# A change to a kernel

A Trainium2 kernel in raw Bass. Each change is traced through the code before it is run; then its result is given, and at the end why.

## The inputs

From the reference program:

~~~python
D_MODEL = 1024
BATCH = 1
SEQ = 256
DEPTH = 1
MEM_LEN = 256
EPS = 1e-6
DA_HEADS = 4
DA_QK_DIM = 64
DA_V_DIM = 2 * DA_QK_DIM
DA_WIDTH = DA_HEADS * DA_V_DIM
QK_WIDTH = DA_HEADS * 2 * DA_QK_DIM
POOL_WINDOWS = (2, 4, 8, 16)
POOL_GROUPS = len(POOL_WINDOWS)
POOL_WIDTH = D_MODEL - DA_WIDTH
POOL_GROUP_DIM = POOL_WIDTH // POOL_GROUPS
MIX_WIDTH = DA_WIDTH + POOL_WIDTH
IN_WIDTH = 2 * QK_WIDTH + DA_WIDTH + POOL_WIDTH
ROPE_THETA = 500000.0
ROPE_DIM = DA_QK_DIM // 4
BLOCK_Q = 128
X_HEADS = 4
X_HEAD_DIM = D_MODEL // X_HEADS
D_FF = -(-(8 * D_MODEL) // (3 * 256)) * 256
DEPTH_2 = 2
RET_HEADS = 4
RET_DK = 128
RET_DV = 128
RET_CHUNK = 128
ROPE_BASE = 10000.0
NSA_HEADS = 8
NSA_KV_GROUPS = 2
NSA_HPG = NSA_HEADS // NSA_KV_GROUPS
NSA_HD = 64
CMP_BLOCK = 32
CMP_STRIDE = 16
SLC_BLOCK = 64
N_SELECT = 8
FORCED_LOCAL = 2
FORCE_BONUS = 1.0e4
WINDOW = 512
Q_BLOCK = 128
HGRN_HEADS = 8
HGRN_DK = D_MODEL // HGRN_HEADS
HGRN_DV = D_MODEL // HGRN_HEADS
HGRN_CHUNK = 64
def setup_inputs(seed=0):
    out = dict(first_inputs(seed))
    for name, value in second_inputs(seed + 1).items():
        if name != "x":
            out[name + "_2"] = value
    return out
def setup_inputs(seed=0):
    import zlib
    import numpy as np
    out = dict(_drawn_inputs(seed))
    spreads = {}
    factors = {'lambda_k1': 2.851,
     'lambda_q2': 3.004,
     'g_subln': 4.361,
     'g_mix_post': 3.166,
     'g_x_pre': 3.662,
     'g_x_post': 11.748,
     'g_ffn_pre': 9.649,
     'g_ffn_post': 20.283,
     'cmp_pos_k_2': 33.501,
     'cmp_w1_k_2': 3.064,
     'cmp_w2_k_2': 2.983,
     'cmp_pos_v_2': 18.45,
     'hgrn_norm_g_2': 67.453,
     'norm_mix_g_2': 2.974,
     'norm_ffn_g_2': 7.033}
    for name, (base, spread) in spreads.items():
        noise = np.random.default_rng([zlib.crc32(name.encode()), seed]).standard_normal(out[name].shape)
        drawn = base * np.exp(spread * noise) if base else spread * noise
        out[name] = __import__('jax').numpy.asarray(drawn.astype(out[name].dtype))
    for name, factor in factors.items():
        out[name] = (out[name] * factor).astype(out[name].dtype)
    return out
~~~

## The kernel

This version passes the check below. Parts that the changes do not touch are left out, as marked.

~~~python
import math
from contextlib import ExitStack
import numpy as np
import concourse.bass as bass
from concourse import mybir
ALU = mybir.AluOpType
ACT = mybir.ActivationFunctionType
AX = mybir.AxisListType.X
F32 = mybir.dt.float32
F32R = mybir.dt.float32r
I32 = mybir.dt.int32
P = 128
D = 1024
S = 256
NT = S // P
KT = D // P
# ... lines 17 to 19 left out
FF = 2816
FT = FF // P
UNIT = 2048
RING = 4
# ... lines 24 to 29 left out
GU, DN = 2 * (FF // 256), FF // 256
PHASES = [("in", 8), ("kv", 5), ("out", 2), ("kv5", 1), ("out2", 2), ("kv6", 2), ("xq", 4), ("xo", 4), ("gu0", GU), ("dn0", DN),
          ("ev", 14), ("eo", 4), ("gu1", GU), ("dn1", DN), ("od", 16), ("oo", 4),
          ("gu2", GU), ("dn2", DN)]
BASE = {}
# ... lines 35 to 44 left out
N_OF = dict(PHASES, out=4)
LATE_UNIT = {5: BASE["kv5"], 6: BASE["kv6"], 7: BASE["kv6"] + 1}
def sum_at(ph, j):
    return BASE["out2"] + j - 2 if ph == "out" and j >= 2 else BASE[ph] + j
# ... lines 49 to 54 left out
POW_COL = {}
# ... lines 56 to 85 left out
def build(nc, stream, x_in, mem_in, pos_in, gains_in, rows_in, consts_in, poolm_in, wpool_in, retm_in,
# ... lines 87 to 89 left out
    def sem(name):
        if name not in sems:
            sems[name] = ctx.enter_context(nc.semaphore(name))
        return sems[name]
    def sb(stack, name, shape, dt=F32):
        return stack.enter_context(nc.sbuf_tensor("s_" + name, shape, dt))
    with ctx:
        raw = sb(ctx, "raw", [P, RING, UNIT])
        whi = sb(ctx, "whi", [P, RING, UNIT], F32R)
        wlo = sb(ctx, "wlo", [P, RING, UNIT], F32R)
        xn = sb(ctx, "xn", [P, NT, D])
# ... lines 101 to 103 left out
        xTh, xTl = x2[:, :, 0:S], x2[:, :, S:2 * S]
# ... lines 105 to 118 left out
        def gain(name, k=0):
            a, _ = GAIN[name]
            return gains[:, a + k:a + k + 1]
        ident = const("ident")
# ... lines 123 to 150 left out
        hTh = sb(f_, "hTh", [P, FT, S], F32R)
        hTl = sb(f_, "hTl", [P, FT, S], F32R)
# ... lines 153 to 206 left out
        GT = ctx.enter_context(nc.psum_tensor("GT", [P, 4, 512], F32))
        DD = ctx.enter_context(nc.psum_tensor("D", [P, 4, 512], F32))
        G, TB = [GT[:, i, :] for i in range(2)], [GT[:, 2 + i, :] for i in range(2)]
        DB = [DD[:, i, :] for i in range(4)]
        hi_ready, lo_ready, unit_done = sem("hi_ready"), sem("lo_ready"), sem("unit_done")
# ... lines 212 to 214 left out
        NORMS = [("g_mix_pre", "x0", None), ("g_mem", "mem", None), ("g_x_pre", "x1", 1),
# ... lines 216 to 228 left out
        def pow_at(name):
            return POWS.index(name)
        banks = {f"{k}{i}": b[i] for k, b in (("G", G), ("D", DB), ("T", TB)) for i in range(len(b))}
        def sum_banks(ph):
            return [banks[k] for k in SUMS[ph]]
        def norm_banks(n):
            if n == 2:
                return [DB[2], DB[3], TB[0], TB[1]]
            ph = {3: "xo", 4: "dn0", 5: "eo", 6: "dn1", 7: "oo"}.get(n)
            return DB if ph is None else [b for k, b in banks.items() if k not in SUMS[ph]]
        def late_kv_bank(j):
            return {5: TB[0], 6: DB[0], 7: DB[1]}[j]
        def wait_sum(eng, ph, c):
            if c < 3:
                eng.wait_ge(sem("sum_done"), 3 * list(SUMS).index(ph) + c + 1)
            else:
                eng.wait_ge(unit_done, sum_at(ph, N_OF[ph] - 1) + 1)
# ... lines 246 to 256 left out
        def _(sp):
            for t in range(NT):
                sp.dma_start(xn[:, t, :], x_in[t * P:(t + 1) * P, :]).then_inc(sem(f"x_in{t}"), 16)
# ... lines 260 to 274 left out
            for c, ready in ((0, "out_scaled"), (1, "out_scaled"), (3, "last_scaled")):
                sp.wait_ge(sem(ready), c + 1 if c < 3 else 1)
# ... lines 277 to 280 left out
        def _(pool):
# ... lines 282 to 287 left out
            def load_row(r, version):
                pool.wait_ge(sem("x_part"), 4 * version)
# ... lines 290 to 331 left out
            pool.wait_ge(sem("x_part"), 4 * 5)
# ... lines 333 to 341 left out
        def _(act):
            def split(u, i=None):
                if u >= N_UNITS:
                    return
                k = 0 if i is None else i
                act.wait_ge(landed[u % RING], k * 16 + 16 * (u // RING + (u % RING > 0)))
                if u >= RING:
                    act.wait_ge(unit_done, k * RING + (u - RING + 1))
                n = KT * NG_COLS if u == NG_UNIT else UNIT
                nc.scalar.activation(whi[:, u % RING, 0:n], raw[:, u % RING, 0:n], ACT.Copy)\
                    .then_inc(hi_ready, 1)
            def norm_squares(n, src, scratch, version=None, parts=range(4)):
                for c in parts:
                    if version is not None:
                        act.wait_ge(sem("x_part"), 4 * (version - 1) + c + 1)
                    if n == 0 and c % 2 == 0:
# ... lines 358 to 363 stand in the diff
                        act.wait_ge(sem("norm_tr"), 4 * n + kt // 2 + 1)
                    nc.scalar.activation(dst[:, kt, :], halves(norm_banks(n)[kt // 2][:])[:, kt % 2, :], ACT.Copy,
                                         scale=gain(NORMS[n][0], kt)).then_inc(sem("norm_hi"), 1)
            def rb_copy(n):
                act.wait_ge(sem("rb_spread"), n - 2)
# ... lines 369 to 375 stand in the diff
                split(last + RING)
            def evac_rows(u, dst, col, func=ACT.Copy):
                act.wait_ge(unit_done, u + 1)
                for t in range(NT):
                    ins = nc.scalar.activation(dst[:, t, :], halves(G[bank(u)][:])[:, t, :], func,
                                               scale=col[:, t:t + 1])
                ins.then_inc(bank_read[bank(u)], 1)
            def evac(u, dst, func=ACT.Copy, scale=1.0):
                act.wait_ge(unit_done, u + 1)
                nc.scalar.activation(dst, halves(G[bank(u)][:]), func, scale=scale)\
                    .then_inc(bank_read[bank(u)], 1)
            def rope_raw(j, u, buf, which):
                act.wait_ge(unit_done, u + 1)
                if j >= 2:
                    act.wait_ge(sem("rope_done" + which), j - 1)
                w = 32 if which == "_a" else 64
                for dst in range(0, P, w):
# ... lines 393 to 400 stand in the diff
                        act.wait_ge(sem("up_scale"), 1)
                        scale = up_scale[:, c // 2:c // 2 + 1]
                    nc.scalar.activation(chunk(y, c), sum_banks(ph)[c][:], ACT.Square, scale=scale,
                                         accum_out=ss[:, 24 + c:25 + c]).then_inc(sem("post_sq"), 1)
            def sum_splits(ph):
                for j in range(N_OF[ph] - 2):
                    split(BASE[ph] + j + RING)
            def mlp(f):
                u0, p0 = BASE[f"gu{f}"], f * (GU // 2)
                def pair(q, i=None):
                    k = 0 if i is None else i
                    act.wait_ge(sem("gate_sum"), k * 2 + (p0 + q + 1))
# ... lines 413 to 415 left out
                    act.wait_ge(sem("h_made"), k * 2 + (p0 + q + 1))
                    dst = hTh[:, 2 * q:2 * q + 2, :] if i is None else hTh[:, bass.ds(i * 4 + 2 * q, 2), :]
                    nc.scalar.activation(dst, halves(hb[:, q % 2, :]), ACT.Copy).then_inc(sem("h_hi"), 1)
# ... lines 419 to 430 left out
            for i in range(4):
                norm_hi(0, xTh, (2 * i, 2 * i + 1))
                act.wait_ge(sem(f"first_in{i}"), 16)
                nc.scalar.activation(whi[:, 0, 512 * i:512 * i + 512], raw[:, 0, 512 * i:512 * i + 512],
                                     ACT.Copy).then_inc(sem("first_hi") if i < 3 else hi_ready, 1)
# ... lines 436 to 438 left out
            def evac_scaled(u, dst):
                act.wait_ge(unit_done, u + 1)
                act.wait_ge(rstd_ready, pow_at("x0.1") + 1)
                for t in range(NT):
                    ins = nc.scalar.activation(dst[:, t, :], halves(G[bank(u)][:])[:, t, :], ACT.Copy,
                                               scale=rstd[:, POW_COL[f"x0.{t}"]])
# ... lines 445 to 465 left out
            for gp in range(2):
                act.wait_ge(sem("pooled"), gp + 1)
                nc.scalar.activation(sm[:, gp, :, :], halves(TB[gp][:]), ACT.Copy).then_inc(sem("pooled_out"), 1)
            rope_raw(3, u0 + 7, qraw, "_a")
            for g in range(4):
                if g % 2 == 0:
                    act.wait_ge(sem("pool_mix"), g // 2 + 1)
                nc.scalar.activation(xTh[:, 4 + g, :], halves(DB[2 + g // 2][:])[:, g % 2, :], ACT.Copy,
                                     scale=gain("pool_scale", g)).then_inc(sem("pool_hi"), 1)
# ... lines 475 to 477 left out
            def exps(s):
                kend = P * (s % 2 + 1)
                act.wait_ge(sem("da_max"), s + 1)
                for m in range(2):
                    ins = nc.scalar.activation(sm[:, s % 2, m, 0:kend], sm[:, s % 2, m, 0:kend], ACT.Exp,
                                               bias=small[:, 8 + 2 * (s % 2) + m:9 + 2 * (s % 2) + m],
                                               scale=0.125,
# ... lines 485 to 492 left out
            def late_kv_evac(j):
                act.wait_ge(unit_done, LATE_UNIT[j] + 1)
# ... lines 495 to 500 left out
            for h in range(4):
                kv_evac(h + 1)
                for s in (2 * h, 2 * h + 1):
# ... lines 504 to 507 left out
                    nc.scalar.activation(aT[:, s % 2, 0:n], TB[s % 2][:, 0:n], ACT.Copy).then_inc(sem("aT"), 1)
# ... lines 509 to 517 left out
            for hp in range(2):
                act.wait_ge(sem("da_T"), hp + 1)
                nc.scalar.activation(xTh[:, 2 * hp:2 * hp + 2, :], halves(DB[hp][:]), ACT.Copy,
                                     scale=small[:, 20:21]).then_inc(sem("da_hi"), 1)
# ... lines 522 to 533 left out
            def x_exp(h):
                act.wait_ge(sem("x_max"), h + 1)
                for t in range(NT):
                    ins = nc.scalar.activation(px[:, h % 2, t, :], halves(DB[h % 2][:])[:, t, :], ACT.Exp,
                                               bias=small[:, 24 + 2 * (h % 2) + t:25 + 2 * (h % 2) + t],
                                               scale=xq_scale[:, t:t + 1],
# ... lines 540 to 547 left out
            def x_hi(h):
                act.wait_ge(sem("x_out"), h + 1)
                nc.scalar.activation(xTh[:, 2 * h:2 * h + 2, :], halves(DB[2 + h % 2][:]), ACT.Copy)\
# ... lines 551 to 564 left out
            x_hi(0)
            x_exp(3)
            x_T(2)
            x_hi(1)
            x_T(3)
# ... lines 570 to 579 stand in the diff
            for j in range(2):
                split(u0 + j + RING)
            act.wait_ge(bank_read[bank(u0 + 2)], bank_reads(u0 + 3)[bank(u0 + 2)])
            for half in range(2):
                for g in range(2):
                    ins = nc.scalar.activation(kc2[64 * half:64 * half + 64, :, g, :],
                                               halves(braw[64 * g:64 * g + 64, 0, :]), ACT.Copy)
# ... lines 587 to 589 left out
            for half in range(2):
                for g in range(2):
                    ins = nc.scalar.activation(ksT[64 * half:64 * half + 64, :, g, :],
                                               halves(braw[64 * g:64 * g + 64, 1, :]), ACT.Copy)
            ins.then_inc(sem("ks_out"), 1)
            split(u0 + 3 + RING)
            act.wait_ge(unit_done, u0 + 6)
            for t in range(NT):
                nc.scalar.activation(gat[:, t, :], G[t][:, 256:256 + NG_COLS], ACT.Sigmoid, scale=e0[:, t:t + 1])\
                    .then_inc(sem("gates_open"), 1)
            for t in range(NT):
                nc.scalar.activation(vsw[:, t, :], G[t][:, 0:256], ACT.Copy, scale=e0[:, t:t + 1])\
# ... lines 602 to 641 left out
            nc.scalar.activation(pc[:], pc[:], ACT.Exp, scale=0.125).then_inc(sem("cmp_exp"), 1)
# ... lines 643 to 703 left out
            def hg_hi(b):
                act.wait_ge(sem("hg_T"), b + 1)
                dst = ah if b < 2 else xTh
                nc.scalar.activation(dst[:, 2 * b:2 * b + 2, :], halves(DB[b][:]), ACT.Copy,
                                     scale=gain("hgrn")).then_inc(sem("hg_hi"), 1)
# ... lines 709 to 741 left out
        def _(dve):
# ... lines 743 to 747 left out
            def split(u, i=None):
                if u >= N_UNITS:
                    return
                k = 0 if i is None else i
                dve.wait_ge(hi_ready, k * RING + (u + 1))
                n = KT * NG_COLS if u == NG_UNIT else UNIT
                nc.vector.tensor_tensor(wlo[:, u % RING, 0:n], raw[:, u % RING, 0:n],
                                        whi[:, u % RING, 0:n], ALU.subtract).then_inc(lo_ready, 1)
# ... lines 756 to 761 left out
                    .then_inc(ms_ready, 1)
            def norm_mean(n, name, t):
                dve.wait_ge(sem("norm_sq"), 4 * n + 2 * t + 2 if n else 4)
                tile_mean(name, t, 16)
            def mem_scaled(t):
# ... lines 767 to 772 stand in the diff
                        dve.wait_ge(sem("norm_hi"), KT * n + kt + 2)
                    nc.vector.scalar_tensor_tensor(
                        dst_l[:, kt, :], halves(norm_banks(n)[kt // 2][:])[:, kt % 2, :], gain(NORMS[n][0], kt),
                        dst_h[:, kt, :], ALU.mult, ALU.subtract).then_inc(sem("xT_ready"), 1)
            def scaled_rstd(dst, name, factor):
                dve.wait_ge(rstd_ready, pow_at(name + ".1") + 1)
                return nc.vector.tensor_scalar(dst, rstd[:, POW_COL[name + ".0"].start:POW_COL[name + ".1"].stop],
# ... lines 780 to 786 stand in the diff
                if between is not None:
                    between()
                split(last + RING)
            def evac_scaled(u, dst, src=None):
                dve.wait_ge(unit_done, u + 1)
                nc.vector.tensor_tensor(dst, halves((G[bank(u)] if src is None else src)[:]), same_rows(rb[:], 2),
                                        ALU.mult)\
                    .then_inc(bank_read[bank(u)], 1)
            def rope_turn(j, dst, buf, which):
                dve.wait_ge(sem("rope_raw" + which), j + 1)
                sin = sinT if which == "_a" else rsin
                link(nc.vector.tensor_tensor(halves(buf[:, j % 2, :]), halves(buf[:, j % 2, :]),
                                             same_rows(sin[:], 2), ALU.mult))
                nc.vector.tensor_tensor(dst, dst, halves(buf[:, j % 2, :]), ALU.add)\
                    .then_inc(sem("rope_done" + which), 1)
            def rope_cos(j, u, dst, which):
                dve.wait_ge(sem("rope_raw" + which), j + 1)
# ... lines 804 to 810 stand in the diff
                    dve.wait_ge(sem("post_sq"), 4 * k0 + c + 1)
                    if ph == "dn0":
                        ins = nc.vector.scalar_tensor_tensor(chunk(y, c), o[c][:], rstd[:, POW_COL[f"x2.{c // 2}"]],
                                                             g[c], ALU.mult, ALU.mult)
                    else:
                        ins = nc.vector.tensor_tensor(chunk(y, c), o[c][:], g[c], ALU.mult)
                    if c % 2:
                        link(ins)
                def update(c):
                    k = POW_COL[f"{name}.{c // 2}"]
                    dve.wait_ge(rstd_ready, pow_at(f"{name}.{c // 2}") + 1)
                    nc.vector.scalar_tensor_tensor(chunk(xn, c), chunk(y, c), rstd[:, k], chunk(xn, c),
                                                   ALU.mult, ALU.add).then_inc(sem("x_part"), 1)
                dve.wait_ge(sem("gb_in"), 16 * (k0 + 1))
                gained(0)
                dve.wait_ge(sem("post_sq"), 4 * k0 + 2)
# ... lines 827 to 834 stand in the diff
                update(2)
                update(3)
            def add_sum(ph, late=None, gained=None):
                for c in range(4):
                    wait_sum(dve, ph, c)
                    if late is None:
                        ins = nc.vector.tensor_tensor(chunk(xn, c), sum_banks(ph)[c][:], chunk(xn, c), ALU.add)
                    else:
                        ins = nc.vector.scalar_tensor_tensor(chunk(xn, c), sum_banks(ph)[c][:],
                                                             rstd[:, POW_COL[f"{late}.{c // 2}"]], chunk(xn, c),
                                                             ALU.mult, ALU.add)
                    ins.then_inc(sem("x_part"), 1)
                    if gained is not None and c == 1:
                        dve.wait_ge(sem("x_part"), 4 * 6 + 1)
                        gained(0)
                        norm_mean(8, "fin", 0)
            def sum_splits(ph):
                for j in range(N_OF[ph] - 2):
                    split(BASE[ph] + j + RING)
            def mlp(f):
                u0, p0 = BASE[f"gu{f}"], f * (GU // 2)
                def both_halves(dst, b):
                    return nc.vector.reduce_sum(halves(dst), b.rearrange("p f (a s) -> p f s a", a=2), AX)
                def pair(q, i=None):
                    k = 0 if i is None else i
                    gate, up = gate_up_banks(q)
                    dve.wait_ge(unit_done, k * 4 + (u0 + 2 * q + 1))
# ... lines 862 to 864 left out
                    dve.wait_ge(sem("gate_read"), k * 2 + (p0 + q + 1))
# ... lines 866 to 868 left out
                    dve.wait_ge(unit_done, k * 4 + (u0 + 2 * q + 2))
                    if i is not None or p0 + q >= 2:
                        dve.wait_ge(sem("h_hi"), k * 2 + (p0 + q - 1))
                    both_halves(hb[:, q % 2, :], up).then_inc(sem("up_sum"), 1)
                    dve.wait_ge(sem("up_sum"), k * 2 + (p0 + q + 1))
                    dve.wait_ge(sem("silu_made"), k * 2 + (p0 + q + 1))
# ... lines 875 to 877 left out
                    dve.wait_ge(sem("h_hi"), k * 2 + (p0 + q + 1))
                    at_ = slice(2 * q, 2 * q + 2) if i is None else bass.ds(i * 4 + 2 * q, 2)
                    nc.vector.tensor_tensor(hTl[:, at_, :], halves(hb[:, q % 2, :]), hTh[:, at_, :],
                                            ALU.subtract).then_inc(sem("h_lo"), 1)
# ... lines 882 to 952 left out
            for j in range(4):
# ... lines 954 to 956 left out
                if j == 3:
                    for g in range(4):
                        if g % 2 == 0:
                            dve.wait_ge(sem("pool_hi"), g + 2)
                        nc.vector.scalar_tensor_tensor(xTl[:, 4 + g, :], halves(DB[2 + g // 2][:])[:, g % 2, :],
                                                       gain("pool_scale", g), xTh[:, 4 + g, :], ALU.mult,
                                                       ALU.subtract).then_inc(sem("pool_lo"), 1)
# ... lines 964 to 994 left out
            def da_copy(s):
                h, t = s // 2, s % 2
                dve.wait_ge(sem("da_out"), s + 1)
                nc.vector.tensor_copy(un[:, t, P * h:P * h + P], TB[t][:, 256:384]).then_inc(sem("da_nat"), 1)
# ... lines 999 to 1027 left out
            for hp in range(2):
                dve.wait_ge(sem("da_hi"), hp + 1)
                nc.vector.scalar_tensor_tensor(xTl[:, 2 * hp:2 * hp + 2, :], halves(DB[hp][:]),
                                               small[:, 20:21], xTh[:, 2 * hp:2 * hp + 2, :], ALU.mult,
                                               ALU.subtract).then_inc(sem("da_lo"), 1)
# ... lines 1033 to 1057 left out
            def x_lo(h):
                dve.wait_ge(sem("x_hi"), h + 1)
                nc.vector.tensor_tensor(xTl[:, 2 * h:2 * h + 2, :], halves(DB[2 + h % 2][:]),
                                        xTh[:, 2 * h:2 * h + 2, :], ALU.subtract).then_inc(sem("x_lo"), 1)
# ... lines 1062 to 1070 left out
            x_probs(2)
            x_lo(0)
            x_max(3)
            x_probs(3)
            x_lo(1)
# ... lines 1076 to 1086 stand in the diff
                evac_scaled(u0, nqT[:, 0:2, :], DB[0])
            norm_rest(4, BASE["dn0"] + DN - 1, first_queries)
            evac_scaled(u0 + 1, nqT[:, 2:4, :])
            split(u0 + RING)
            evac_scaled(u0 + 2, halves(braw[:, 0, :]))
# ... lines 1092 to 1095 left out
            for half in range(2):
                r = slice(64 * half, 64 * half + 64)
# ... lines 1098 to 1151 left out
            def n_lo(hp):
                dve.wait_ge(sem("n_hi"), hp + 1)
                nc.vector.tensor_tensor(nl[:, hp, :], n_out_bank(hp), nh[:, hp, :],
                                        ALU.subtract).then_inc(sem("n_lo"), 1)
# ... lines 1156 to 1183 left out
            def npT_win(h):
# ... lines 1185 to 1187 left out
                nc.vector.tensor_copy(npT[:, h % 2, 1, :], TB[1][:, 0:384]).then_inc(sem("npT_b"), 1)
# ... lines 1189 to 1215 left out
            def ret_copy(h):
                dve.wait_ge(sem("ret_out"), h + 1)
                nc.vector.tensor_copy(on[:].rearrange("p (t h) n -> p h t n", t=2)[:, h, :, :],
                                      halves(TB[h % 2][:, 0:256])).then_inc(sem("ret_nat"), 1)
# ... lines 1220 to 1245 left out
            def ret_lo(hp):
                dve.wait_ge(sem("ret_hi"), hp + 1)
                nc.vector.tensor_tensor(xTl[:, 4 + 2 * hp:6 + 2 * hp, :], halves(DB[hp][:]),
                                        xTh[:, 4 + 2 * hp:6 + 2 * hp, :], ALU.subtract).then_inc(sem("ret_lo"), 1)
# ... lines 1250 to 1310 left out
            def keep(idx, hg):
# ... lines 1312 to 1321 left out
                else:
                    blocks = at[:, g4, :, :].rearrange("p h t n -> p (h t) n")
                    for part in range(2):
                        k = slice(half * part, half * part + half)
                        dst, mask = blocks[k, :, k], same_rows(hgm[k, idx, k], 2 * 4)
# ... lines 1327 to 1329 left out
                        else:
                            s = LEVELS[idx - 1]
                            dst = dst.rearrange("p a (b two s) -> p a b two s", two=2, s=s)[:, :, :, 1, :]
# ... lines 1333 to 1336 left out
            def hg_lo(b):
                dve.wait_ge(sem("hg_hi"), b + 1)
                dst, high = (al, ah) if b < 2 else (xTl, xTh)
# ... lines 1340 to 1418 left out
        def _(pe):
            def passes(out_, stat, mov, start, stop):
                (sh, sl), (mh, ml) = stat, mov
                nc.tensor.matmul(out_, sh, mh, start=start, stop=False)
                nc.tensor.matmul(out_, sh, ml, start=False, stop=False)
                return nc.tensor.matmul(out_, sl, mh, start=False, stop=stop)
            def wait_unit(u, i=None):
                k = 0 if i is None else i
                pe.wait_ge(lo_ready, k * RING + (u + 1))
# ... lines 1428 to 1431 left out
            def columns(u, act_h, act_l, ready=None):
                hi = whi[:, u % RING, :].rearrange("p (k n) -> p k n", k=KT)
                lo = wlo[:, u % RING, :].rearrange("p (k n) -> p k n", k=KT)
                for f in range(2):
                    for kt in range(KT):
                        if ready is not None and f == 0:
                            pe.wait_ge(ready[0], ready[1] + max(kt + 1, 2))
# ... lines 1439 to 1442 left out
            def wide_columns(u, o):
                hi = whi[:, u % RING, :].rearrange("p (k n) -> p k n", k=KT)
                lo = wlo[:, u % RING, :].rearrange("p (k n) -> p k n", k=KT)
# ... lines 1446 to 1457 left out
            def values_and_gates(u):
                n, c = 256 + NG_COLS, UNIT * (u % RING)
                hi, lo = (w[:].rearrange("p r n -> p (r n)")[:, c:c + KT * n].rearrange("p (k n) -> p k n", n=n)
# ... lines 1461 to 1468 left out
                ins.then_inc(unit_done, 2)
            def rows(u, act_h, act_l, ready=None, o=None, between=None):
                hi = whi[:, u % RING, :].rearrange("p (k n) -> p k n", k=KT)
                lo = wlo[:, u % RING, :].rearrange("p (k n) -> p k n", k=KT)
                for t in range(NT):
                    if between is not None and t == 1:
                        between()
                    for kt in range(KT):
                        if ready is not None and t == 0:
                            pe.wait_ge(ready[0], ready[1] + kt + 1)
# ... lines 1479 to 1482 left out
            def unit(u, kind, act_h=None, act_l=None, **kw):
                act_h = xTh if act_h is None else act_h
                act_l = xTl if act_l is None else act_l
                wait_unit(u)
                wait_bank(u)
                kind(u, act_h, act_l, **kw).then_inc(unit_done, 1)
            def late_kv(j, between=None):
                wait_unit(LATE_UNIT[j])
                rows(LATE_UNIT[j], memTh, memTl, o=late_kv_bank(j), between=between).then_inc(unit_done, 1)
            def keep_clock(bank_, times):
                for _ in range(times):
                    nc.tensor.matmul(bank_[:], ident, same_rows(cst[:, 0:256], 2), start=True, stop=True)
            def raw_transposes():
                pe.wait_ge(sem("cst_first_in"), 16)
                for t in range(NT):
                    pe.wait_ge(sem(f"x_in{t}"), 16)
                    for kt in range(KT):
                        c = S * (kt % 2) + P * t
                        ins = nc.tensor.transpose(DB[kt // 2][:, c:c + P], xn[:, t, P * kt:P * kt + P], ident)
                        if t == NT - 1 and kt % 2:
                            ins.then_inc(sem("norm_tr"), 1)
            def first_unit():
                hi, lo = (w[:, 0, :].rearrange("p (k n) -> p k n", k=KT) for w in (whi, wlo))
# ... lines 1506 to 1508 left out
                for i in range(5):
                    if i < 4:
                        pe.wait_ge(sem("norm_hi"), 2 * i + 2)
# ... lines 1512 to 1518 left out
                    if i >= 1:
                        pe.wait_ge(sem("xT_ready"), 2 * i)
# ... lines 1521 to 1528 left out
                ins.then_inc(unit_done, 1)
            def second_unit(u):
                hi, lo = (w[:, u % RING, :].rearrange("p (k n) -> p k n", k=KT) for w in (whi, wlo))
                o = G[bank(u)]
                pe.wait_ge(hi_ready, u + 1)
                for t in range(NT):
                    for kt in range(KT):
# ... lines 1536 to 1538 left out
                        nc.tensor.matmul(o[:, 256 * t:256 * t + 256], xTl[:, kt, c], hi[:, kt, :], start=False,
                                         stop=False)
                wait_unit(u)
                for t in range(NT):
                    for kt in range(KT):
                        ins = nc.tensor.matmul(o[:, 256 * t:256 * t + 256], xTh[:, kt, P * t:P * t + P], lo[:, kt, :],
                                               start=False, stop=kt == KT - 1 and t == 1)
                ins.then_inc(unit_done, 1)
            def mem_transposes():
                o = norm_banks(1)
                for t in range(NT):
                    pe.wait_ge(sem("mem_scaled"), t + 1)
                    for kt in range(KT):
                        c = S * (kt % 2) + P * t
                        ins = nc.tensor.transpose(o[kt // 2][:, c:c + P], y[:, t, P * kt:P * kt + P], ident)
                        if t == NT - 1 and kt % 2:
                            ins.then_inc(sem("norm_tr"), 1)
            def chunk_transposes(n, c):
                o, t = norm_banks(n), c // 2
                pe.wait_ge(sem("x_part"), 4 * (NORMS[n][2] - 1) + c + 1)
                for kt in range(4 * (c % 2), 4 * (c % 2) + 4):
                    col = S * (kt % 2) + P * t
# ... lines 1561 to 1566 stand in the diff
                for f in range(2):
# ... lines 1568 to 1577 stand in the diff
                block_low(u, o, n, 1, first)
                chunk_transposes(n, 3)
# ... lines 1580 to 1585 stand in the diff
                boundary(n, u, low, 1)
                for kt in range(KT):
                    pe.wait_ge(sem("xT_ready"), KT * n + kt + 1)
                    if kt >= 4:
                        block_low(u, low, n, kt, 1)
                    for f in range(2):
                        c = slice(P * f, P * f + P)
                        if kt == 0:
                            nc.tensor.matmul(o[:, f, 0:S], hi[:, kt, c], xTh[:, kt, :], start=False, stop=False)
                            nc.tensor.matmul(o[:, f, S:2 * S], hi[:, kt, c], xTl[:, kt, :], start=False, stop=False)
                        else:
                            ins = nc.tensor.matmul(o[:, f, :], hi[:, kt, c], x2[:, kt, :], start=False,
# ... lines 1598 to 1603 stand in the diff
                boundary(n, u, half, 0)
                for kt in range(KT):
                    pe.wait_ge(sem("xT_ready"), KT * n + kt + 1)
                    if kt >= 4:
                        block_low(u, half, n, kt, 0)
                    for f in range(2):
                        c = slice(P * f, P * f + P)
                        nc.tensor.matmul(half(f), hi[:, kt, c], xTh[:, kt, :], start=False, stop=False)
                        ins = nc.tensor.matmul(half(f), hi[:, kt, c], xTl[:, kt, :], start=False,
                                               stop=kt == KT - 1 and f == 1)
                ins.then_inc(unit_done, 1)
            def first_queries():
                u, n = BASE["xq"], 2
                hi, lo = (w[:, u % RING, :].rearrange("p (k n) -> p k n", k=KT) for w in (whi, wlo))
                wait_unit(u)
                wait_bank(u)
                for kt in range(KT):
                    pe.wait_ge(sem("xT_ready"), KT * n + max(kt + 1, 2))
                    for f in range(2):
                        c = slice(P * f, P * f + P)
                        ins = passes(G[bank(u)][:, S * f:S * f + S], (hi[:, kt, c], lo[:, kt, c]),
                                     (xTh[:, kt, :], xTl[:, kt, :]), kt == f == 0, kt == KT - 1 and f == 1)
                ins.then_inc(unit_done, 1)
# ... lines 1627 to 1633 left out
            def sum_unit(ph, j, act_h=None, act_l=None, first=None, late=False, n=None, between={}, scores=None):
                act_h = xTh if act_h is None else act_h
                act_l = xTl if act_l is None else act_l
                u, last = sum_at(ph, j), N_OF[ph] - 1
                wait_unit(u)
                hi = whi[:, u % RING, :].rearrange("p (k n) -> p k n", k=2)
                lo = wlo[:, u % RING, :].rearrange("p (k n) -> p k n", k=2)
                if first is None:
                    first = 2 * (PAIRS[ph][j] if ph in PAIRS else j)
                for b, o in enumerate(sum_banks(ph)):
                    c, w = slice(P * (b // 2), P * (b // 2) + P), slice(512 * (b % 2), 512 * (b % 2) + 512)
                    if n is not None and b == 3:
                        chunk_transposes(n, 0)
                    if b in between:
                        between[b]()
                    if scores is not None and b >= 2:
                        pe.wait_ge(sem(scores), b + 1)
                    if late and SUMS[ph][b][0] == "G":
                        k = int(SUMS[ph][b][1])
                        pe.wait_ge(bank_read[k], bank_reads(BASE[ph])[k])
                    for kk in range(2):
                        if n is not None and b == 3 and kk == 1:
                            chunk_transposes(n, 2)
                        ins = passes(o[:], (act_h[:, first + kk, c], act_l[:, first + kk, c]),
                                     (hi[:, kk, w], lo[:, kk, w]), j == 0 and kk == 0, j == last and kk == 1)
                    if j == last and b < 3:
                        ins.then_inc(sem("sum_done"), 1)
                ins.then_inc(unit_done, 1)
            def mlp(f):
                u0, p0, n = BASE[f"gu{f}"], f * (GU // 2), [3, 5, 7][f]
                def pair(q, i=None):
                    k = 0 if i is None else i
                    for c, read in ((0, "gate_read"), (1, "up_sum")):
                        u = u0 + 2 * q + c
                        if i is None and q == 0 and c == 0:
# ... lines 1669 to 1672 left out
                        if i is None and q == 1 and c == 1:
                            pe.wait_ge(sem("rb_ready"), 2 * f + 1)
                        if i is not None or p0 + q >= 2:
                            pe.wait_ge(sem(read), k * 2 + (p0 + q - 1))
                        wide_columns(u, gate_up_banks(q)[c]).then_inc(unit_done, 1)
                for q in range(2):
                    pair(q)
                with pe.Fori(1, GU // 4) as i:
                    for q in range(2):
                        pair(q, i)
                for q in range(GU // 4 * 2, GU // 2):
# ... lines 1684 to 1692 stand in the diff
            nc.tensor.matmul(TB[0][:, 0:256], gb[:, 0:P], gb[:, 0:256], start=True, stop=True)
            raw_transposes()
            u0 = BASE["in"]
            first_unit()
            second_unit(u0 + 1)
            pe.wait_ge(rstd_ready, pow_at("x0.1") + 1)
            for t in range(NT):
                ins = nc.tensor.matmul(TB[1][:, P * t:P * t + P], rstd[:, POW_COL[f"x0.{t}"]].broadcast_to([P, P]),
                                       ident, start=True, stop=True)
# ... lines 1702 to 1723 left out
            pe.wait_ge(sem("xT_ready"), 16)
# ... lines 1725 to 1799 left out
            def x_scores(h):
                n = bank_reads(u0 + h + 1)
                pe.wait_ge(bank_read[bank(u0 + h)], n[bank(u0 + h)])
                if h == 0:
                    pe.wait_ge(sem("xT_ready"), 24)
# ... lines 1805 to 1822 left out
            def x_out(h):
                pe.wait_ge(sem("x_pT"), h + 1)
                if h >= 2:
                    pe.wait_ge(sem("x_lo"), h - 1)
# ... lines 1827 to 1842 left out
            x_scores(3)
            x_transposes(2)
            x_out(1)
            pe.wait_ge(sem("x_lo"), 1)
            sum_unit("xo", 0, scores="x_exp")
# ... lines 1848 to 1856 stand in the diff
                if h >= 2:
                    pe.wait_ge(sem("ret_probs"), h - 1)
                nc.tensor.matmul(DB[h % 2][:, 0:256], rkT[:, h, 0:P], rqT[:, h, :], start=True, stop=True)
                nc.tensor.matmul(DB[h % 2][:, 256:384], rkT[:, h, P:S], rqT[:, h, P:S], start=True, stop=True)\
                    .then_inc(sem("ret_scores"), 1)
            def ret_out(h):
# ... lines 1863 to 1865 left out
                c = slice(P * h, P * h + P)
                o = TB[h % 2]
# ... lines 1868 to 1996 left out
            def level(idx, hg):
                if idx == 0 and hg == 0:
                    pe.wait_ge(sem("xT_ready"), 56)
# ... lines 2000 to 2189 left out
~~~

## The check

Each version is built for the chip and then run in the instruction-level simulator with its race detector on. The run must end, and the outputs must be finite and agree with the reference within bounds. A version can fail by a data race, a semaphore race, a deadlock, NaN or inf, wrong values, a read of memory that it has not written, or a refusal by the build. The simulator fills memory that was never written with NaN and refuses most reads of bytes that still belong to an earlier tile. The race detector takes semaphore waits and drains, with what follows from them, as order. Queue order serves between TensorE's matmuls and transposes, except in the row-tile case below; on another engine it does not order a compute instruction's write after an earlier compute instruction's read, whatever the distance. It also counts as data races, when nothing orders them, two engines on one PSUM bank and 32-partition quadrant, reads included; two matmuls from different row tiles of one tiling mode into one bank and quadrant; and two Pool instructions in which different Q7 cores both read or both write the same 16 partitions, the cores being counted from each operand's start partition. A wait on an engine's compute instruction covers its earlier compute instructions. Most reads of SBUF or PSUM bytes last written under another tensor's name are refused, padding included.

## Change 1, to the kernel above

~~~diff
--- before.py
+++ after.py
@@ -358,6 +358,17 @@
                         act.wait_ge(sem(f"x_in{c // 2}"), 16)
                     nc.scalar.activation(scratch(c), chunk(src, c), ACT.Square, scale=D ** -0.5,
                                          accum_out=ss[:, 16 + c:17 + c]).then_inc(sem("norm_sq"), 1)
+            def tile_hi(n, t):
+                for kt in range(KT):
+                    if kt % 2 == 0:
+                        if t == 0:
+                            act.wait_ge(sem("first_tr"), 4 * (n - 3) + kt // 2 + 1)
+                        else:
+                            act.wait_ge(sem("norm_tr"), 4 * n + kt // 2 + 1)
+                    col = S * (kt % 2) + P * t
+                    nc.scalar.activation(xTh[:, kt, P * t:P * t + P], norm_banks(n)[kt // 2][:, col:col + P], ACT.Copy,
+                                         scale=gain(NORMS[n][0], kt))\
+                        .then_inc(sem("norm_hi" if t else "first_tile_hi"), 1)
             def norm_hi(n, dst, kts=range(KT)):
                 for kt in kts:
                     if kt % 2 == 0:
@@ -369,7 +380,10 @@
                 nc.scalar.activation(rb[:], DB[3][:, 0:S], ACT.Copy).then_inc(sem("rb_ready"), 1)
             def norm(n, last, first):
                 norm_squares(n, xn, lambda c: chunk(y, c), NORMS[n][2], range(first))
-                norm_hi(n, xTh)
+                if n < 5:
+                    tile_hi(n, 1)
+                else:
+                    norm_hi(n, xTh)
                 norm_squares(n, xn, lambda c: chunk(y, c), NORMS[n][2], range(first, 4))
                 split(last - 1 + RING)
                 rb_copy(n)
@@ -393,8 +407,10 @@
                     ins = nc.scalar.activation(buf[dst:dst + w, j % 2, :], G[bank(u)][dst ^ w:(dst ^ w) + w, :],
                                                ACT.Copy)
                 ins.then_inc(sem("rope_raw" + which), 1)
-            def post_squares(ph):
+            def post_squares(ph, n=None):
                 for c in range(4):
+                    if n is not None and c == 3:
+                        tile_hi(n, 0)
                     wait_sum(act, ph, c)
                     scale = D ** -0.5
                     if ph == "dn0":
@@ -570,10 +586,10 @@
             x_hi(2)
             x_hi(3)
             sum_splits("xo")
-            post_squares("xo")
+            post_squares("xo", 3)
             norm(3, BASE["xo"] + 3, 2)
             mlp(0)
-            post_squares("dn0")
+            post_squares("dn0", 4)
             norm(4, BASE["dn0"] + DN - 1, 2)
             u0 = BASE["ev"]
             e0 = rstd[:, POW_COL["e0.0"].start:POW_COL["e0.1"].stop]
@@ -767,6 +783,18 @@
                 dve.wait_ge(rstd_ready, pow_at(f"mem.{t}") + 1)
                 nc.vector.tensor_scalar(y[:, t, :], y[:, t, :], rstd[:, POW_COL[f"mem.{t}"]], None, ALU.mult)\
                     .then_inc(sem("mem_scaled"), 1)
+            def tile_lo(n, t):
+                for kt in range(KT):
+                    c, col = slice(P * t, P * t + P), S * (kt % 2) + P * t
+                    if kt % 2 == 0:
+                        if t == 0:
+                            dve.wait_ge(sem("first_tile_hi"), KT * (n - 3) + kt + 2)
+                        else:
+                            dve.wait_ge(sem("norm_hi"), KT * n + kt + 2)
+                    nc.vector.scalar_tensor_tensor(
+                        xTl[:, kt, c], norm_banks(n)[kt // 2][:, col:col + P], gain(NORMS[n][0], kt), xTh[:, kt, c],
+                        ALU.mult, ALU.subtract)\
+                        .then_inc(sem("xT_ready" if t else "first_tile_lo"), 1)
             def norm_lo(n, dst_h, dst_l, kts=range(KT)):
                 for kt in kts:
                     if kt % 2 == 0:
@@ -780,7 +808,10 @@
                                                factor, None, ALU.mult)
             def norm_rest(n, last, between=None):
                 name = NORMS[n][1]
-                norm_lo(n, xTh, xTl)
+                if n < 5:
+                    tile_lo(n, 1)
+                else:
+                    norm_lo(n, xTh, xTl)
                 norm_mean(n, name, 0)
                 norm_mean(n, name, 1)
                 split(last - 1 + RING)
@@ -804,7 +835,7 @@
                 cos = cosT if which == "_a" else rcos
                 nc.vector.tensor_tensor(dst, halves(G[bank(u)][:]), same_rows(cos[:], 2), ALU.mult)\
                     .then_inc(bank_read[bank(u)], 1)
-            def post_norm(k0, ph, name):
+            def post_norm(k0, ph, name, n=None):
                 o = sum_banks(ph)
                 g = [gb[:, 512 * (c % 2):512 * (c % 2) + 512] for c in range(4)]
                 def gained(c):
@@ -827,8 +858,13 @@
                 tile_mean(name, 0, 24)
                 gained(1)
                 update(0)
-                gained(2)
-                update(1)
+                if n is None:
+                    gained(2)
+                    update(1)
+                else:
+                    update(1)
+                    gained(2)
+                    tile_lo(n, 0)
                 dve.wait_ge(sem("post_sq"), 4 * k0 + 4)
                 tile_mean(name, 1, 24)
                 gained(3)
@@ -1076,11 +1112,11 @@
             x_lo(2)
             x_lo(3)
             sum_splits("xo")
-            post_norm(1, "xo", "p_x")
+            post_norm(1, "xo", "p_x", 3)
             norm_rest(3, BASE["xo"] + 3)
             scaled_rstd(up_scale, "x2", D ** -0.5).then_inc(sem("up_scale"), 1)
             mlp(0)
-            post_norm(2, "dn0", "p_ffn")
+            post_norm(2, "dn0", "p_ffn", 4)
             u0 = BASE["ev"]
             def first_queries():
                 dve.wait_ge(sem("rb_ready"), 2)
@@ -1561,6 +1597,64 @@
                     ins = nc.tensor.transpose(o[kt // 2][:, col:col + P], xn[:, t, P * kt:P * kt + P], ident)
                     if t == NT - 1 and kt % 2:
                         ins.then_inc(sem("norm_tr"), 1)
+                    elif n in (3, 4) and kt % 2:
+                        ins.then_inc(sem("first_tr"), 1)
+            def last_sums(ph, n, read, ready):
+                last = N_OF[ph] - 1
+                act_h, act_l = (xTh, xTl) if ph == "xo" else (hTh, hTl)
+                for b, o in enumerate(sum_banks(ph)):
+                    c, w = slice(P * (b // 2), P * (b // 2) + P), slice(512 * (b % 2), 512 * (b % 2) + 512)
+                    for j in (last - 1, last):
+                        u = sum_at(ph, j)
+                        if b == 0:
+                            pe.wait_ge(sem(read), ready + j + 1)
+                            wait_unit(u)
+                        hi = whi[:, u % RING, :].rearrange("p (k n) -> p k n", k=2)
+                        lo = wlo[:, u % RING, :].rearrange("p (k n) -> p k n", k=2)
+                        for kk in range(2):
+                            if b == 3 and j < last and kk == 1:
+                                chunk_transposes(n, 0)
+                                chunk_transposes(n, 1)
+                            k = 2 * j + kk
+                            ins = passes(o[:], (act_h[:, k, c], act_l[:, k, c]), (hi[:, kk, w], lo[:, kk, w]), False,
+                                         j == last and kk == 1)
+                    if b < 3:
+                        ins.then_inc(sem("sum_done"), 1)
+                ins.then_inc(unit_done, 2)
+            def first_tiles(u, n, dst, one_bank):
+                hi, lo = (w[:, u % RING, :].rearrange("p (k n) -> p k n", k=KT) for w in (whi, wlo))
+                def high_tokens(t, kt):
+                    if t == 0:
+                        pe.wait_ge(sem("first_tile_hi"), KT * (n - 3) + kt + 1)
+                    else:
+                        pe.wait_ge(sem("norm_hi"), KT * n + kt + 1)
+                    for f in range(2):
+                        nc.tensor.matmul(dst(f, 0, t), lo[:, kt, P * f:P * f + P], xTh[:, kt, P * t:P * t + P],
+                                         start=t == kt == 0 and (f == 0 or not one_bank), stop=False)
+                    for f in range(2):
+                        nc.tensor.matmul(dst(f, 0, t), hi[:, kt, P * f:P * f + P], xTh[:, kt, P * t:P * t + P],
+                                         start=False, stop=False)
+                def low_tokens(t, kt):
+                    if t == 0:
+                        pe.wait_ge(sem("first_tile_lo"), KT * (n - 3) + kt + 1)
+                    else:
+                        pe.wait_ge(sem("xT_ready"), KT * n + kt + 1)
+                    for f in range(2):
+                        ins = nc.tensor.matmul(dst(f, 1, t), hi[:, kt, P * f:P * f + P], xTl[:, kt, P * t:P * t + P],
+                                               start=False, stop=t == 1 and kt == KT - 1 and (f == 1 or not one_bank))
+                    return ins
+                wait_unit(u)
+                for t in range(NT):
+                    for kt in range(KT):
+                        high_tokens(t, kt)
+                        if kt >= 2:
+                            low_tokens(t, kt - 2)
+                    for kt in range(KT - 2, KT):
+                        ins = low_tokens(t, kt)
+                    if t == 0:
+                        chunk_transposes(n, 2)
+                        chunk_transposes(n, 3)
+                ins.then_inc(unit_done, 1)
             def block_low(u, o, n, kt, first):
                 lo = wlo[:, u % RING, :].rearrange("p (k n) -> p k n", k=KT)
                 pe.wait_ge(sem("norm_hi"), KT * n + kt + 1)
@@ -1568,10 +1662,6 @@
                     nc.tensor.matmul(o(f), lo[:, kt, P * f:P * f + P], xTh[:, kt, :], start=kt == 0 and f <= first,
                                      stop=False)
             def boundary(n, u, o, first):
-                if n < 5:
-                    chunk_transposes(n, 0)
-                    keep_clock(norm_banks(n)[3], 2)
-                    chunk_transposes(n, 2)
                 chunk_transposes(n, 1)
                 wait_unit(u)
                 block_low(u, o, n, 0, first)
@@ -1580,6 +1670,9 @@
                 block_low(u, o, n, 2, first)
                 block_low(u, o, n, 3, first)
             def first_wide(u, o, n):
+                if n == 3:
+                    first_tiles(u, n, lambda f, part, t: o[:, f, S * part + P * t:S * part + P * t + P], False)
+                    return
                 def low(f):
                     return o[:, f, 0:S]
                 hi = whi[:, u % RING, :].rearrange("p (k n) -> p k n", k=KT)
@@ -1598,6 +1691,9 @@
                                                    stop=kt == KT - 1)
                 ins.then_inc(unit_done, 1)
             def first_columns(u, n):
+                if n == 4:
+                    first_tiles(u, n, lambda f, part, t: DB[0][:, S * f + P * t:S * f + P * t + P], True)
+                    return
                 def half(f):
                     return DB[0][:, S * f:S * f + S]
                 hi = whi[:, u % RING, :].rearrange("p (k n) -> p k n", k=KT)
@@ -1684,9 +1780,11 @@
                     pair(q)
                 pe.wait_ge(sem("gate_read"), p0 + GU // 2 - 1)
                 pe.wait_ge(sem("up_sum"), p0 + GU // 2 - 1)
-                for d in range(DN):
+                for d in range(DN - 2 if f == 0 else DN):
                     pe.wait_ge(sem("h_lo"), p0 + d + 1)
                     sum_unit(f"dn{f}", d, hTh, hTl, n=6 if f == 1 and d == DN - 1 else None)
+                if f == 0:
+                    last_sums("dn0", 4, "h_lo", p0)
             pe.wait_ge(sem("warm_in"), 1)
             for _ in range(2):
                 nc.tensor.matmul(TB[0][:], gb[:, 0:P], gb[:, 0:512], start=True, stop=True)
@@ -1848,9 +1946,9 @@
             x_transposes(3)
             x_out(2)
             x_out(3)
-            for j in range(1, 4):
-                pe.wait_ge(sem("x_lo"), j + 1)
-                sum_unit("xo", j)
+            pe.wait_ge(sem("x_lo"), 2)
+            sum_unit("xo", 1)
+            last_sums("xo", 3, "x_lo", 0)
             mlp(0)
             u0 = BASE["ev"]
             def ret_scores(h):
~~~

### Trace

1. Hunks in order.
- ACT `tile_hi(n, t)`: writes a 128-token half of `xTh` from the norm banks; waits `first_tr` or `norm_tr`; raises `first_tile_hi` or `norm_hi`.
- ACT `norm`: for n<5, `tile_hi(n, 1)` replaces `norm_hi`.
- `post_squares(ph, n)`: runs `tile_hi(n, 0)` before c=3. Callers "xo" and "dn0" pass 3 and 4.
- DVE `tile_lo`: writes `xTl` halves; raises `first_tile_lo` or `xT_ready`. `norm_rest` uses it for n<5.
- `post_norm`: with n set, the order is `update(1)`, `gained(2)`, `tile_lo(n, 0)`.
- PE: `chunk_transposes` raises `first_tr` for token tile 0. `last_sums` merges the last two sum units. `first_tiles` is new. `boundary` loses a block, `first_wide`/`first_columns` branch, and the loops over dn0 and xo shorten.

2. Counts of the new semaphores. For n=3, chunk 0 covers kt 0..3 and raises `first_tr` at kt 1 and 3; chunk 1 raises it at 5 and 7, giving 4. `tile_hi(3,0)` waits 1, 2, 3, 4. For n=4 the waits are 5..8 after four more. `first_tile_hi` gains 8 per n; `tile_lo(3,0)` waits 2, 4, 6, 8 and PE waits 1..8; for n=4, 10..16 and 9..16. `norm_tr` was raised only for t=1 and still gains 4. `norm_hi` and `xT_ready` gain 8 from the t=1 halves, so later absolute waits such as 56 stay valid.

3. Can the new order deadlock? On xo, PE runs b=0,1,2 of `last_sums`, raising `sum_done` three times, and at b=3, j=2, kk=1 waits for `x_part` of chunks 0 and 1. DVE needs `post_sq` 4*k0+2, then a mean and rstd, then `update(0)` and `update(1)`. Neither needs c=3. ACT finishes squares 0..2 on `sum_done`, then waits `first_tr` in `tile_hi`. PE transposes, finishes b=3 and raises `unit_done` by 2. ACT takes c=3. DVE's `gained(2)` needs the third `post_sq`, raised before `tile_hi`; `tile_lo(3,0)` needs only ACT's tile. No cycle forms.

4. Does the merged `unit_done` starve a split? On xo, `sum_splits` covers j=0,1, whose units were finished separately. For DN=11 it covers j=0..8, and units 0..8 still go through `sum_unit`. The last unit, j=10, is loaded and split as j=6 plus RING. Splits for `last-1+RING` and `last+RING` stand in `norm` and `norm_rest`, after both halves. A rise of 2 meets the thresholds for both units, after both units' last reads.

5. Does `tile_hi(3,0)` overwrite operands that xo still reads? For b=0,1 the stationary columns are 0:128; for b=2,3 `c = slice(P * (b // 2), ...)` gives 128:256. The ACT write covers 0:128. PE's `first_tr` comes after b=0,1, and TensorE matmuls complete in order, as the Trainium skill's TensorE page states. `xTl` columns 0:128 are written after `first_tile_hi`, which inherits that order. Columns 128:256 change only after chunk 2, behind all of `last_sums`. On dn0 the sums read `hTh`/`hTl`, so `xTh` is free.

6. Are the transposes' banks free during b=3? On xo, `scores="x_exp"` for b>=2 points to D0 and D1, while `x_out` uses D2 and D3 and `x_transposes` uses T. That leaves G0, G1 for b=0,1 and D2, D3, T0, T1 for the norm. D2/D3 readers are closed by the `x_lo` wait of 4; T readers by `x_pT` before `x_out(3)`. On dn0, `h_lo` reaching p0+11 follows the last pair's gate and up reads, so the even pair's banks are free.

7. Does `first_tiles` start before the sum-bank readers finish? The old boundary waited for chunk 2, hence for `gained(3)`; now t=0 waits only for the first tile. For n=3 the output is the even gate bank pair. The `rb_ready` wait at q=1, c=1 fits the rb spread in D3 being in the odd up banks, so the even gate is G0/G1: b=0,1. `first_tile_hi` follows x_part 1, hence `gained(0)` and linked `gained(1)`, and ACT's squares. For n=4 the output is D0. It must be sum bank 0 or 1 of dn0, since `gained(2)` could still read bank 2. The `SUMS` table is left out; the odd group being D0..D3 in natural order would put D0 at b=0. This cannot be fully closed from the printed lines.

8. PSUM conflicts within the norm banks. ACT reads bank kt//2 for both kt; DVE waits kt+2, so ACT has left the bank. PE's chunk 2 reuses the banks after `low_tokens(0, 7)` waited for all eight `first_tile_lo`. Chunk 2 writes banks 0,1, each raised on `norm_tr` when its odd kt completes, and chunk 3 writes 2,3. No reader meets the writer.

9. Accumulation flags. The Trainium skill's PSUM page says a start clears bits over the whole bank. For n=3 each f has its own bank and starts once at t=kt=0; the low-part columns and t=1 columns then find bits clear and overwrite. For n=4 f=0 alone starts, f=1 columns overwrite first. Later t=1 writes never start. The products are lo·xTh, hi·xTh, hi·xTl for all kt: `low_tokens` covers 0..5 in the loop and 6,7 after.

10. Update order on DVE. `gained(1)` is linked before `update(0)` and `update(1)`, covering y chunks 0 and 1. `gained(2)` has no link itself, but `gained(3)` links afterwards, before `update(2)`. `tile_lo` takes one PSUM tensor, one SBUF tensor and a [P,1] scalar: legal. Its `xTh` read is under the same tensor name as the ACT write.

11. Does another user of `norm`/`norm_rest` with n<5 exist? `rb_copy(n)` waits `n - 2`, and PE expects `rb_ready` 1 for f=0, so `norm` begins at n=3. An unseen `norm_rest(2)` is not printed. `boundary`'s removed block is replaced for n=3 and 4 by early returns; n>=5 never entered it.

12. Weighing: no fault is found. The riskiest access is `first_tiles` writing D0 for n=4 while `gained(2)` or `gained(3)` may run; it is closed by `first_tile_hi` if D0 is among the first two dn0 sum banks. The next is the `xTh` write under b=3, closed by the column split and `first_tr`. The forecast is a pass, the residual risk being a PSUM bank race.

Verdict before the run: it passes the check (chance of passing: 84 in 100).

### Result

The version passed the check.

## Why change 1 passed

A near version failed with a data race:

~~~text
PsumBankConflict: PSUM bank conflict (core 0): DVE READ(GT) and the earlier Activation READ(GT) both use PSUM bank 2, partitions 0-31, and nothing orders them: the earlier instruction is Activation instruction #168 and engine DVE is only synchronized with Activation instructions through #165.
Prior Instruction I-526 : ACT Activation out=[dt.float32r@s_x2_set+1536:[[4096, 128], [1, 128]]] in=[dt.float32@GT_set+1408:[[2048, 128], [1, 128]], 0, dt.float32@s_gains_set+27:[[326, 128], [1, 1]], 0] func=ActivationFunctionType.Copy  update:S[first_tile_hi]++1
[cut]
~~~

From that version to this one (the hunks that bear on the fault; 5 others are left out):

~~~diff
--- before.py
+++ after.py
@@ -363,11 +361,11 @@
             def tile_hi(n, t):
                 for kt in range(KT):
-                    if kt % 4 == 0:
+                    if kt % 2 == 0:
                         if t == 0:
-                            act.wait_ge(sem("first_tr"), 2 * (n - 3) + kt // 4 + 1)
+                            act.wait_ge(sem("first_tr"), 4 * (n - 3) + kt // 2 + 1)
                         else:
-                            act.wait_ge(sem("norm_tr"), 4 * n + kt // 2 + 2)
-                    nc.scalar.activation(xTh[:, kt, P * t:P * t + P],
-                                         norm_banks(n)[2 * t + kt // 4][:, P * (kt % 4):P * (kt % 4) + P], ACT.Copy,
+                            act.wait_ge(sem("norm_tr"), 4 * n + kt // 2 + 1)
+                    col = S * (kt % 2) + P * t
+                    nc.scalar.activation(xTh[:, kt, P * t:P * t + P], norm_banks(n)[kt // 2][:, col:col + P], ACT.Copy,
                                          scale=gain(NORMS[n][0], kt))\
                         .then_inc(sem("norm_hi" if t else "first_tile_hi"), 1)
@@ -788,12 +786,13 @@
             def tile_lo(n, t):
                 for kt in range(KT):
-                    c = slice(P * t, P * t + P)
-                    if t == 0:
-                        dve.wait_ge(sem("first_tile_hi"), KT * (n - 3) + kt + 1)
-                    else:
-                        dve.wait_ge(sem("norm_hi"), KT * n + kt + 1)
+                    c, col = slice(P * t, P * t + P), S * (kt % 2) + P * t
+                    if kt % 2 == 0:
+                        if t == 0:
+                            dve.wait_ge(sem("first_tile_hi"), KT * (n - 3) + kt + 2)
+                        else:
+                            dve.wait_ge(sem("norm_hi"), KT * n + kt + 2)
                     nc.vector.scalar_tensor_tensor(
-                        xTl[:, kt, c], norm_banks(n)[2 * t + kt // 4][:, P * (kt % 4):P * (kt % 4) + P],
-                        gain(NORMS[n][0], kt), xTh[:, kt, c], ALU.mult, ALU.subtract)\
+                        xTl[:, kt, c], norm_banks(n)[kt // 2][:, col:col + P], gain(NORMS[n][0], kt), xTh[:, kt, c],
+                        ALU.mult, ALU.subtract)\
                         .then_inc(sem("xT_ready" if t else "first_tile_lo"), 1)
             def norm_lo(n, dst_h, dst_l, kts=range(KT)):
~~~

The easiest place to break is ACT and DVE reading the same PSUM norm bank. `tile_hi` reads `norm_banks(n)[kt // 2]` for two consecutive `kt`. `tile_lo` reads that bank too, but waits at each even `kt` for `first_tile_hi` (t=0) or `norm_hi` (t=1) to reach its base plus `kt + 2`. Both ACT reads of the bank are then complete, and later ACT reads of this tile go to other banks. The second token tile reaches these banks only after `low_tokens(0, 7)` has required the eighth `first_tile_lo`.

The near version put four `kt` in one bank, `norm_banks(n)[2 * t + kt // 4]`, yet DVE waited only for `kt + 1`. Its message fits exactly. GT offset 1408 is bank 2, column 384, and `s_x2_set+1536` is `kt` 3 of tile 0, Activation #168. DVE was synchronized through #165, three instructions earlier, which is `kt` 0. So DVE's read, likely `kt` 0, could meet ACT's read of `kt` 3 in the bank.

The rule is in the message and in the Trainium skill's PSUM page: two engines may not use one bank and quadrant at once, reads against reads included. The page measured the ScalarE and VectorE read pair as an error on trn2. This kernel on a chip: not run.

The trace in hindsight. Step 8 decided it: "DVE waits kt+2, so ACT has left the bank" is the very protection the near version lacked, although step 12 ranked D0 and the `xTh` write as riskier. Recounted: the `first_tile_hi` waits of `tile_lo` on ACT are 2 to 8, then 10 to 16; `sum_splits` for 11 units covers 0 to 8. Steps 6 and 7 rested on the left-out `SUMS` and `gate_up_banks`, step 6 also on unprinted readers of the T banks, and step 4 on the unprinted place of the dn0 splits. The pass settles, for the simulator, the D0 doubt of step 7 and the bank reuse of step 6.

To carry over. When a per-tile evacuation by ACT and DVE is regrouped over PSUM banks, check that DVE's wait count covers every ACT read of the bank it is about to read, not only the element it needs.
